# Pacing of the FFN weight loads against the PE stream, and retiming of the RMS-norm tasks in a hand-scheduled hybrid block

A Trainium2 kernel in raw Bass for eight cores, reviewed for correctness before it was run.

## The reference

~~~python
import jax, jax.numpy as jnp
from jax import lax
import numpy as np
D_MODEL = 1024
BATCH = 2
SEQ = 8192
DEPTH = 1
N_GROUPS = 3
HEADS_PER_GROUP = 4
HEAD_DIM = 128
DILATED_CONFIGS = ((128, 1), (512, 4), (2048, 16))
ATTN_WIDTH = N_GROUPS * HEADS_PER_GROUP * HEAD_DIM
ATTN_OUT = HEADS_PER_GROUP * HEAD_DIM
CONV_WIDTH = D_MODEL
CONV_K = 3
D_FF = 2816
EPS = 1e-6
N_MOD = 9
IN_SIZES = (ATTN_WIDTH, ATTN_WIDTH, ATTN_WIDTH, CONV_WIDTH, CONV_WIDTH, CONV_WIDTH, D_MODEL, D_MODEL)
IN_WIDTH = sum(IN_SIZES)
IN_SPLITS = tuple(int(s) for s in np.cumsum(IN_SIZES)[:-1])
kernel_name = "hybrid_dilated_attn_shortconv_macaron_adaln"
def rms_norm(x, g):
    x32 = x.astype(jnp.float32)
    y = x32 * lax.rsqrt(jnp.mean(x32 * x32, axis=-1, keepdims=True) + EPS)
    return (y * g.astype(jnp.float32)).astype(x.dtype)
def modulate(h, shift, scale):
    return h * (1.0 + scale[:, None, :]) + shift[:, None, :]
def swiglu(h, w_gate, w_up, w_down):
    return (jax.nn.silu(h @ w_gate) * (h @ w_up)) @ w_down
def dilated_band_attention(q, k, v, window, dilation):
    B, S, H, E = q.shape
    nw = window // dilation
    L = S // dilation
    nb = -(-L // nw)
    Lp = nb * nw
    def to_blocks(t):
        t = t.reshape(B, L, dilation, H, E).transpose(0, 2, 3, 1, 4)
        t = jnp.pad(t, ((0, 0), (0, 0), (0, 0), (0, Lp - L), (0, 0)))
        return t.reshape(B, dilation, H, nb, nw, E)
    def with_prev(t):
        prev = jnp.pad(t[:, :, :, :-1], ((0, 0), (0, 0), (0, 0), (1, 0), (0, 0), (0, 0)))
        return jnp.concatenate([prev, t], axis=4)
    qb = to_blocks(q)
    kc = with_prev(to_blocks(k))
    vc = with_prev(to_blocks(v))
    s = jnp.einsum('brhnqe,brhnke->brhnqk', qb, kc) * (E ** -0.5)
    qi = jnp.arange(nw)
    kj = jnp.arange(2 * nw)
    rel = nw + qi[:, None] - kj[None, :]
    band = (rel >= 0) & (rel <= nw)
    key_pos = jnp.arange(nb)[:, None] * nw - nw + kj[None, :]
    mask = band[None, :, :] & (key_pos >= 0)[:, None, :]
    s = jnp.where(mask, s, -jnp.inf)
    m = jnp.max(s, axis=-1, keepdims=True)
    p = jnp.exp(s - m)
    denom = jnp.sum(p, axis=-1, keepdims=True)
    o = jnp.einsum('brhnqk,brhnke->brhnqe', p, vc) / denom
    lse = (m + jnp.log(denom))[..., 0]
    o = o.reshape(B, dilation, H, Lp, E)[:, :, :, :L].transpose(0, 3, 1, 2, 4).reshape(B, S, H, E)
    lse = lse.reshape(B, dilation, H, Lp)[:, :, :, :L].transpose(0, 3, 1, 2).reshape(B, S, H)
    return o, lse
def hybrid_mixer(h, w_in, q_norm, k_norm, conv_w, w_attn_branch, w_conv_branch, w_out):
    B, S, _ = h.shape
    proj = h @ w_in
    q, k, v, u, b_gate, c_gate, g_attn, g_conv = jnp.split(proj, IN_SPLITS, axis=-1)
    q = rms_norm(q.reshape(B, S, N_GROUPS, HEADS_PER_GROUP, HEAD_DIM), q_norm).astype(jnp.float32)
    k = rms_norm(k.reshape(B, S, N_GROUPS, HEADS_PER_GROUP, HEAD_DIM), k_norm).astype(jnp.float32)
    v = v.reshape(B, S, N_GROUPS, HEADS_PER_GROUP, HEAD_DIM).astype(jnp.float32)
    outs, lses = [], []
    for g, (window, dilation) in enumerate(DILATED_CONFIGS):
        o_g, lse_g = dilated_band_attention(q[:, :, g], k[:, :, g], v[:, :, g], window, dilation)
        outs.append(o_g)
        lses.append(lse_g)
    weights = jax.nn.softmax(jnp.stack(lses, axis=0), axis=0)
    o = jnp.einsum('gbsh,gbshe->bshe', weights, jnp.stack(outs, axis=0))
    y_attn = o.reshape(B, S, ATTN_OUT).astype(h.dtype) @ w_attn_branch
    xc = c_gate * u
    xp = jnp.pad(xc, ((0, 0), (CONV_K - 1, 0), (0, 0)))
    conv = xp[:, 0:S] * conv_w[0]
    for j in range(1, CONV_K):
        conv = conv + xp[:, j:j + S] * conv_w[j]
    y_conv = (b_gate * conv) @ w_conv_branch
    merged = jax.nn.sigmoid(g_attn) * y_attn + jax.nn.sigmoid(g_conv) * y_conv
    return merged @ w_out
def setup_inputs(seed: int = 0) -> dict:
    key = jax.random.key(seed)
    ks = jax.random.split(key, 24)
    f32 = jnp.float32
    L, D = DEPTH, D_MODEL
    def nrm(k, shape, scale):
        return jax.random.normal(k, shape, f32) * scale
    return {
        'x': nrm(ks[0], (BATCH, SEQ, D), 1.0),
        'c': nrm(ks[1], (BATCH, D), 1.0),
        'w_ada': nrm(ks[2], (L, D, N_MOD * D), 0.5 * D ** -0.5),
        'b_ada': nrm(ks[3], (L, N_MOD * D), 0.01),
        'norm_ffn1': 1.0 + nrm(ks[4], (L, D), 0.01),
        'ffn1_w_gate': nrm(ks[5], (L, D, D_FF), D ** -0.5),
        'ffn1_w_up': nrm(ks[6], (L, D, D_FF), D ** -0.5),
        'ffn1_w_down': nrm(ks[7], (L, D_FF, D), D_FF ** -0.5),
        'norm_mix': 1.0 + nrm(ks[8], (L, D), 0.01),
        'w_in': nrm(ks[9], (L, D, IN_WIDTH), D ** -0.5),
        'q_norm': 1.0 + nrm(ks[10], (L, HEAD_DIM), 0.01),
        'k_norm': 1.0 + nrm(ks[11], (L, HEAD_DIM), 0.01),
        'conv_w': nrm(ks[12], (L, CONV_K, CONV_WIDTH), CONV_K ** -0.5),
        'w_attn_branch': nrm(ks[13], (L, ATTN_OUT, D), ATTN_OUT ** -0.5),
        'w_conv_branch': nrm(ks[14], (L, CONV_WIDTH, D), CONV_WIDTH ** -0.5),
        'w_out': nrm(ks[15], (L, D, D), D ** -0.5),
        'norm_ffn2': 1.0 + nrm(ks[16], (L, D), 0.01),
        'ffn2_w_gate': nrm(ks[17], (L, D, D_FF), D ** -0.5),
        'ffn2_w_up': nrm(ks[18], (L, D, D_FF), D ** -0.5),
        'ffn2_w_down': nrm(ks[19], (L, D_FF, D), D_FF ** -0.5),
    }
def reference(x, c, w_ada, b_ada, norm_ffn1, ffn1_w_gate, ffn1_w_up, ffn1_w_down,
              norm_mix, w_in, q_norm, k_norm, conv_w, w_attn_branch, w_conv_branch, w_out,
              norm_ffn2, ffn2_w_gate, ffn2_w_up, ffn2_w_down):
    c_act = jax.nn.silu(c)
    for l in range(DEPTH):
        mod = c_act @ w_ada[l] + b_ada[l]
        sh1, sc1, gt1, sh2, sc2, gt2, sh3, sc3, gt3 = jnp.split(mod, N_MOD, axis=-1)
        h = modulate(rms_norm(x, norm_ffn1[l]), sh1, sc1)
        x = x + 0.5 * gt1[:, None, :] * swiglu(h, ffn1_w_gate[l], ffn1_w_up[l], ffn1_w_down[l])
        h = modulate(rms_norm(x, norm_mix[l]), sh2, sc2)
        x = x + gt2[:, None, :] * hybrid_mixer(h, w_in[l], q_norm[l], k_norm[l], conv_w[l],
                                               w_attn_branch[l], w_conv_branch[l], w_out[l])
        h = modulate(rms_norm(x, norm_ffn2[l]), sh3, sc3)
        x = x + 0.5 * gt3[:, None, :] * swiglu(h, ffn2_w_gate[l], ffn2_w_up[l], ffn2_w_down[l])
    return x
~~~

## The kernel before

This version passed the check below.

Parts that the change does not touch are left out, as marked.

~~~python
from contextlib import ExitStack
import numpy as np
import ml_dtypes
import concourse.bass as bass
import concourse.mybir as mybir
from concourse.bass_utils import run_bass_kernel_spmd
F32 = mybir.dt.float32
BF16 = mybir.dt.bfloat16
AF = mybir.ActivationFunctionType
ALU = mybir.AluOpType
EPS = 1e-6
D = 1024
KC = 8
DFF = 2816
T = 2048
NT = 16
INW = 9728
class Op:
    __slots__ = ("i", "eng", "fn", "deps", "chan", "chan_val", "needs_inc", "inc_val", "waits", "vc")
    def __init__(self, i, eng, fn, chan):
        self.i = i
        self.eng = eng
        self.fn = fn
        self.chan = chan
        self.chan_val = 0
        self.deps = ()
        self.needs_inc = False
        self.inc_val = 0
        self.waits = ()
        self.vc = None
class Mem:
    def __init__(self, n):
        self.n = n
        self.w = np.full(n, -1, np.int32)
        self.r = {}
class Prog:
    ENGS = ("pe", "act", "dve", "pool", "sp")
    BLK = {"pe": "tensor", "act": "scalar", "dve": "vector", "pool": "gpsimd", "sp": "sync"}
    OUTS = ("out", "accum_out")
# ... lines 40 to 46 left out
    def place(self, ap):
# ... lines 48 to 68 left out
        return got
    def op(self, eng, name, *args, chan=None, after=(), **kw):
        fn = (name, args, kw)
        op = Op(len(self.ops), eng, fn, chan)
# ... lines 73 to 79 left out
        key = eng if chan is None else ("c", chan)
        deps = {o.i for o in after}
        is_bank = lambda nm: nm.startswith("ps") and nm[2:].isdigit()
        touched = []
        for a in ins:
# ... lines 85 to 91 left out
            if is_bank(name_):
                for k2, arr in m.r.items():
                    if k2 != key:
                        deps.add(int(arr[ix].max()))
            touched.append((m, ix, False))
        for a in outs:
            if a.tensor.name in self.untracked:
# ... lines 99 to 104 left out
            for k2, arr in m.r.items():
                deps.add(int(arr[ix].max()))
            touched.append((m, ix, True))
        for m, ix, wr in touched:
            if not wr:
# ... lines 110 to 120 left out
        if chan is not None:
# ... lines 122 to 124 left out
            if n > 1 and chan != "const":
                deps.add(self.chan_last[chan].i)
            self.chan_last[chan] = op
        dl = []
        for d in deps:
            o = self.ops[d]
            if eng == "pe" and o.eng == "pe" and o.chan is None:
                continue
            if o.chan is None:
                o.needs_inc = True
            dl.append(o)
        dl.sort(key=lambda o: -o.i)
# ... lines 137 to 139 left out
    def done(self, eng, ops):
        op = Op(len(self.ops), eng, None, None)
        for o in ops:
            if o.chan is None:
                o.needs_inc = True
        op.deps = tuple(sorted(ops, key=lambda o: -o.i))
        self.ops.append(op)
    def settle(self):
        cnt = {e: 0 for e in self.ENGS}
        known = {e: {} for e in self.ENGS}
        total = {c: 16 * n for c, n in self.chan_count.items()}
        for op in self.ops:
# ... lines 152 to 167 left out
            for k, v in waits:
                best[k] = max(best.get(k, 0), v)
            op.waits = tuple(best.items())
            if op.chan is None and op.needs_inc:
# ... lines 172 to 177 left out
    def emit(self, nc):
        self.settle()
        with ExitStack() as st:
            sems = {("e", e): st.enter_context(nc.semaphore("s_" + e)) for e in self.ENGS}
            for i, c in enumerate(self.chan_count):
                sems[("c", c)] = st.enter_context(nc.semaphore("c_%d" % i))
# ... lines 184 to 201 left out
class Task:
    def __init__(self, gen, ready):
        self.gen = gen
        self.ready = ready
        self.done = False
class Lanes:
    def __init__(self, P):
        self.P = P
        self.lanes = {}
        self.hold = 0.0
    def spawn(self, lane, gen, delay=0.0):
        t = Task(gen, self.P.t + delay)
        self.lanes.setdefault(lane, []).append(t)
        return t
    def step(self, lane):
# ... lines 217 to 221 left out
        except StopIteration:
            t.done = True
            q.pop(0)
    def tick(self):
# ... lines 226 to 239 left out
def build_nc():
    nc = bass.Bass("TRN2", target_bir_lowering=False)
    def din(name, shape, dt=F32):
        return nc.dram_tensor(name, list(shape), dt, kind="ExternalInput").ap()
# ... lines 244 to 252 left out
    bcol_d = din("bcol", [128, 9 * KC])
    f1 = (din("ffn1_w_gate", [D, DFF]), din("ffn1_w_up", [D, DFF]), din("ffn1_w_down", [DFF, D]))
    f2 = (din("ffn2_w_gate", [D, DFF]), din("ffn2_w_up", [D, DFF]), din("ffn2_w_down", [DFF, D]))
    win_d = din("w_in", [D, INW])
# ... lines 257 to 261 left out
    out_d = nc.dram_tensor("out", [128, NT, D], F32, kind="ExternalOutput").ap()
    x1s_d = nc.dram_tensor("x1s", [128, NT, D], F32).ap()
    h2s_d = nc.dram_tensor("h2s", [128, KC, T], BF16).ap()
    P = Prog()
# ... lines 266 to 268 left out
    L = Lanes(P)
    st = ExitStack()
    sb = lambda name, shape, dt: st.enter_context(nc.sbuf_tensor(name, list(shape), dt))
    A = sb("A", [128, 32768], BF16)
    B = sb("B", [128, 16384], BF16)
    C = sb("C", [128, 16384], BF16)
    Dw = sb("Dw", [128, 24576], BF16)
    E = sb("E", [128, 8192], BF16)
    ident = sb("ident_s", [128, 128], BF16)
    masks = sb("masks_s", [128, 6, 128], BF16)
    ones_bf = sb("ones_s", [128, 128], BF16)
    gtrows = sb("gtrows", [128, 3, D], BF16)
    cols = sb("cols", [128, 64], F32)
    gcols = sb("gcols_s", [128, 3 * KC], F32)
    qk = sb("qk_s", [128, 4], F32)
    cw = sb("cw_s", [128, KC, 3], F32)
    hm = sb("hm_s", [128, 2], F32)
    cact = sb("cact", [128, KC], F32)
    cactb = sb("cactb", [128, KC], BF16)
    bcol = sb("bcol_s", [128, 9 * KC], F32)
    crep = sb("crep", [128, KC, 128], BF16)
    ssb = sb("ssb", [128, 5 * NT], F32)
    rstd = sb("rstd", [128, 5 * NT], F32)
    mhalf = sb("mhalf", [128, 4], F32)
    h2t = sb("h2t", [128, KC, 2], BF16)
    xch = sb("xch", [128, 4], F32)
    pss = [st.enter_context(nc.psum_tensor("ps%d" % i, [128, 512], F32)) for i in range(8)]
    psb = lambda i: pss[i][:].bitcast(BF16)
    xbuf = A[:].bitcast(F32).rearrange("p (n d) -> p n d", n=NT)
    hT = B[:].rearrange("p (k t) -> p k t", k=KC)
    def mm(out, lhsT, rhs, start, stop):
        cols_ = 1
        for _, c in list(rhs.ap)[1:]:
            cols_ *= c
        P.t += max(cols_ / 2400.0, 0.027)
        return P.op("pe", "matmul", out, lhsT=lhsT, rhs=rhs, start=start, stop=stop)
    def turn(out, in_, chan):
        return P.op("sp", "dma_start_transpose", out=out, in_=in_, chan=chan)
    act = lambda **kw: P.op("act", "activation", **kw)
    tt = lambda eng="dve", **kw: P.op(eng, "tensor_tensor", **kw)
    ts = lambda eng="dve", **kw: P.op(eng, "tensor_scalar", **kw)
    stt = lambda **kw: P.op("dve", "scalar_tensor_tensor", **kw)
    cp = lambda **kw: P.op("dve", "tensor_copy", **kw)
    def tr(out, in_):
        P.t += 0.056
        return P.op("pe", "transpose", out=out, in_=in_, identity=ident[:])
    P.op("sp", "dma_start", out=cact[:], in_=cT_d, chan="c0")
    for i in range(4):
        P.op("sp", "dma_start", out=xbuf[:, i, :], in_=xh_d[:, i, :], chan=("x0", i))
    for dst, src in ((ident[:], ident_d), (gcols[:], gcol_d), (bcol[:], bcol_d), (hm[:], hm_d),
                     (qk[:, 0:2], qk_d), (cw[:], cw_d), (masks[:], masks_d)):
        P.op("sp", "dma_start", out=dst, in_=src, chan="const")
    def load_x(src_d, tg):
        P.op("pool", "dma_start", out=xbuf[:, 4 * tg:4 * tg + 4, :], in_=src_d[:, 4 * tg:4 * tg + 4, :], chan=("xg", tg))
    def wide_load(dst, src, chan):
        return P.op("pool", "dma_start", out=dst, in_=src.rearrange("(k p) n -> p k n", p=128), chan=chan)
    slots = [Dw[:, s * 12288:(s + 1) * 12288] for s in range(2)]
    def slot_views(s):
        b = slots[s]
        return (b[:, 0:4096].rearrange("p (k n) -> p k n", k=KC), b[:, 4096:8192].rearrange("p (k n) -> p k n", k=KC),
                b[:, 8192:12288].rearrange("p (j n) -> p j n", j=4))
    SV = [slot_views(s) for s in range(2)]
    def load_gu(w, s, j0, nj):
        n = nj * 128
        for q in range(4):
            for j, nm in ((0, "wg"), (1, "wu")):
                yield from quiet()
                wide_load(SV[s][j][:, 2 * q:2 * q + 2, 0:n], w[j][q * 256:(q + 1) * 256, j0 * 128:j0 * 128 + n], (nm, s, q))
                yield 3.4
    def load_d(w, s, j0, nj):
        for j in range(nj):
            yield from quiet()
            wide_load(SV[s][2][:, j:j + 1, :], w[2][(j0 + j) * 128:(j0 + j + 1) * 128, :], ("wd", s, j))
            yield 3.4
    def run(gen):
        for _ in gen:
            pass
    def quiet():
        while P.t < L.hold:
            yield L.hold - P.t
    PIECES = [(0, 4), (4, 4), (8, 2), (10, 4), (14, 4), (18, 4)]
    hid = [b.rearrange("p (j t) -> p j t", j=4) for b in (E[:, 0:2048], E[:, 2048:4096], C[:, 4096:6144], C[:, 6144:8192])]
    sgb = [E[:, 4096 + i * 1024:4096 + (i + 1) * 1024].bitcast(F32) for i in range(2)]
    brow = E[0:1, 6144:7168]
    stage = [C[:, 4096 + i * 2048:4096 + (i + 1) * 2048].rearrange("p (k n) -> p k n", k=KC) for i in range(2)]
    class Flat:
        def __init__(self, ap):
            self.full = ap
            self.shape = lambda x: x
            self.parts = [(ap, 0, KC)]
    class Folded:
        def __init__(self, ap):
            self.full = ap
            self.shape = lambda x: x.rearrange("p (a q) -> p a q", a=2)
            self.parts = [(ap[:, 0, :], 0, 4), (ap[:, 1, :], 4, KC)]
    xn_a = [Flat(C[:, 12288 + i * 1024:12288 + (i + 1) * 1024]) for i in range(4)]
    xn_b = [Flat(C[:, i * 1024:(i + 1) * 1024]) for i in range(4)]
    xn_c = [[Flat(Dw[:, o + i * 1024:o + (i + 1) * 1024]) for i in range(4)] for o in (7168, 3072)]
    xn_h = lambda tb: [Folded(hT[:, 2 * i:2 * i + 2, tb * 512:(tb + 1) * 512]) for i in range(4)]
    hss = [C[:, o:o + 4096].rearrange("p (k t) -> p k t", k=KC) for o in (8192, 4096)]
# ... lines 369 to 371 left out
    for half in range(2):
        c = slice(half * 512, (half + 1) * 512)
        for j in range(2):
            wide_load(blk[j][:, :, c], wada_d[:, j * D + half * 512:j * D + (half + 1) * 512], ("blk", j, half))
    for half in range(2):
        c = slice(half * 256, (half + 1) * 256)
        for j, nm in ((0, "wg"), (1, "wu")):
            wide_load(SV[0][j][:, :, c], f1[j][:, c], (nm, "s", half))
        load_x(xh_d, 1 + half)
    P.op("dve", "memset", ones_bf[:], 1.0)
    P.op("dve", "memset", mhalf[:], -0.5)
    P.op("dve", "memset", ssb[:], 0.0)
    P.op("dve", "memset", cols[:, 56:57], EPS)
    P.op("dve", "memset", cols[:, 57:58], 128 * EPS)
    act(out=cact[:], in_=cact[:], func=AF.Silu)
    cp(out=cactb[:], in_=cact[:])
    for k in range(KC):
        ts(out=crep[:, k, :], in0=ones_bf[:], scalar1=cact[:, k:k + 1], scalar2=None, op0=ALU.mult)
    def mod_chunk(j, c4, w, pb=7):
        role, li = j % 3, j // 3
        if role == 2:
            for k in range(KC):
                mm(pss[pb][:, 0:256], crep[:, k, :], w[:, k, :], k == 0, False)
            mm(pss[pb][:, 0:256], ones_bf[0:1, :], brow[:, c4 * 256:(c4 + 1) * 256], False, True)
            ts(out=gtrows[:, li, c4 * 256:(c4 + 1) * 256], in0=pss[pb][:, 0:256], scalar1=0.5, scalar2=None, op0=ALU.mult)
            return
        c = 2 * c4
        for kc in range(2):
            for k in range(KC):
                mm(pss[pb][:, kc:kc + 1], w[:, k, kc * 128:(kc + 1) * 128], cactb[:, k:k + 1], k == 0, k == KC - 1)
        if role == 0:
            tt(out=cols[:, 16 * li + 8 + c:16 * li + 10 + c], in0=pss[pb][:, 0:2], in1=bcol[:, j * KC + c:j * KC + c + 2], op=ALU.add)
        else:
            tt(out=cols[:, 48 + c:50 + c], in0=pss[pb][:, 0:2], in1=bcol[:, j * KC + c:j * KC + c + 2], op=ALU.add)
            stt(out=cols[:, 16 * li + c:16 * li + c + 2], in0=cols[:, 48 + c:50 + c], scalar=1.0,
                in1=gcols[:, li * KC + c:li * KC + c + 2], op0=ALU.add, op1=ALU.mult)
    def mod_task(j):
        if j % 3 == 2:
            P.op("pool", "dma_start", out=brow, in_=bada_d[j * D:(j + 1) * D].rearrange("(o n) -> o n", o=1), chan="brow")
        for c4 in range(4):
            w = stage[c4 % 2]
            wide_load(w, wada_d[:, j * D + c4 * 256:j * D + (c4 + 1) * 256], ("stage", c4 % 2))
            if c4 % 2 == 1:
                yield 24.0
                mod_chunk(j, c4 - 1, stage[0])
                yield 1.0
                mod_chunk(j, c4, stage[1])
                yield 1.0
    def sumsq(tg, xns, ss, i):
        c0 = ss * NT + 4 * tg
        act(out=xns[i].full, in_=xns[i].shape(xbuf[:, 4 * tg + i, :]), func=AF.Square, accum_out=ssb[:, c0 + i:c0 + i + 1])
    def roots(tg, ss):
        c0 = ss * NT + 4 * tg
        ts(out=rstd[:, c0:c0 + 4], in0=ssb[:, c0:c0 + 4], scalar1=1.0 / D, scalar2=EPS, op0=ALU.mult, op1=ALU.add)
        tt("pool", out=rstd[:, c0:c0 + 4], in0=rstd[:, c0:c0 + 4], in1=mhalf[:], op=ALU.pow)
    def scaled(tg, xns, ss, i, other):
        c0 = ss * NT + 4 * tg
        x, r = xns[i].shape(xbuf[:, 4 * tg + i, :]), rstd[:, c0 + i:c0 + i + 1]
        if i % 2 and other == "act":
            act(out=xns[i].full, in_=x, func=AF.Identity, scale=r)
        else:
            ts(other if i % 2 else "pool", out=xns[i].full, in0=x, scalar1=r, scalar2=0.0, op0=ALU.mult, op1=ALU.add)
    def modulated(out, in_, c, acol, scol, eng):
        a, b = cols[:, acol + c:acol + c + 1], cols[:, scol + c:scol + c + 1]
        if eng == "act":
            return act(out=out, in_=in_, func=AF.Identity, scale=a, bias=b)
        else:
            return ts(eng, out=out, in0=in_, scalar1=a, scalar2=b, op0=ALU.mult, op1=ALU.add)
    class Norm:
        def __init__(self, lane, delay, tg, xns, ss, acol, scol, mid=None, post=None, dst=None, hurry=False, settle=11.0,
                     before=None):
            self.tail = None
            self.main = L.spawn(lane, self.head(lane, tg, xns, ss, acol, scol, mid, post, dst, hurry, settle, before), delay)
        def head(self, lane, tg, xns, ss, acol, scol, mid, post, dst, hurry, settle, before):
            if dst is None:
                dst = hT[:, :, tg * 512:(tg + 1) * 512]
            for i in range(4):
                sumsq(tg, xns, ss, i)
                if i % 2:
                    yield 1.0
            if before is not None:
                before()
            roots(tg, ss)
            L.hold = max(L.hold, P.t + 8.0)
            for i in range(4):
                scaled(tg, xns, ss, i, "dve" if hurry else "pool")
                for ap, k0, k1 in xns[i].parts:
                    turn(dst[:, k0:k1, i * 128:(i + 1) * 128], ap, ("tr", i))
            if mid is not None:
                mid()
            self.tail = L.spawn(lane + "t", self.rest(acol, scol, post, dst, hurry), settle)
        def rest(self, acol, scol, post, dst, hurry):
            for c in range(KC):
                m = modulated(dst[:, c, :], dst[:, c, :], c, acol, scol, "dve")
                if c in (2, 5) and not hurry:
                    yield 1.0
            if post is not None:
                yield 3.0
                post(m)
        def finish(self):
            L.finish(self.main)
            L.finish(self.tail)
    def norm_pe(tg, xns, ss, acol, scol):
        for i in range(4):
            sumsq(tg, xns, ss, i)
            if i % 2:
                yield 1.5
        roots(tg, ss)
        yield 1.5
        for i in range(4):
            scaled(tg, xns, ss, i, "act")
# ... lines 483 to 492 left out
    def gu(u, js):
        wg, wu, _ = SV[u.s]
        tk = slice(u.tg * 512, (u.tg + 1) * 512)
        for j in js:
# ... lines 497 to 501 left out
            for k in range(KC):
                mm(pss[2 + pg][:], wu[:, k, j * 128:(j + 1) * 128], hT[:, k, tk], k == 0, k == KC - 1)
            tt(out=hid[u.hb][:, j, :], in0=pss[2 + pg][:], in1=sgb[pg], op=ALU.mult)
            L.tick()
    dctr = [0]
    def down(u, each=None):
        wd = SV[u.s][2]
        for t in range(4):
            n = 4 * u.tg + t
            for hf in range(2):
                pa = 4 + dctr[0] % 3
                dctr[0] += 1
                cs = slice(hf * 512, (hf + 1) * 512)
                for j in range(u.nj):
                    mm(pss[pa][:], hid[u.hb][:, j, t * 128:(t + 1) * 128], wd[:, j, cs], j == 0, j == u.nj - 1)
                tt(out=xbuf[:, n, cs], in0=pss[pa][:], in1=xbuf[:, n, cs], op=ALU.add)
                L.tick()
            if each is not None:
                each(n)
    class Unit:
        pass
    def scale_task(s, nj, gi):
        wd = SV[s][2]
        for j in range(nj):
            tt(out=wd[:, j, :], in0=wd[:, j, :], in1=gtrows[:, gi, :], op=ALU.mult)
            yield 2.5
    def ffn(passes, pre, post, head=None, flip=0, gates=None, each=None, late=None):
        seq = []
        for pi, (w, gi) in enumerate(passes):
            for q, (j0, nj) in enumerate(PIECES):
                seq.append((pi, q, w, gi, j0, nj))
        units, ups, downs = [], {}, {}
        for p, (pi, q, w, gi, j0, nj) in enumerate(seq):
            for tg in range(4):
                u = Unit()
                u.p, u.pi, u.q, u.tg, u.s, u.nj, u.hb, u.gi = p, pi, q, tg, (p + flip) % 2, nj, len(units) % 2 + (2 if gates is not None and p == 0 and tg >= 2 else 0), gi
                units.append(u)
        def load(p, what):
            if p >= len(seq):
                return
            pi, q, w, gi, j0, nj = seq[p]
            s = (p + flip) % 2
            if what == 0:
                ups[p] = L.spawn("up", load_gu(w, s, j0, nj))
                if p == 0:
                    L.finish(ups[p])
            else:
                now = load_d(w, s, j0, nj)
                if p == 0:
                    run(now)
                def both():
                    yield from now
                    yield 20.0
                    yield from scale_task(s, nj, gi)
                downs[p] = L.spawn("down", both())
        if head is not None:
            head(load)
        def opening():
            for u in units[0:4]:
                pre(u)
                if u.tg < 3:
                    gu(u, range(u.nj))
                else:
                    gu(u, range(2))
                    gates()
                    load(1, 0)
                    load(1, 1)
                    gu(u, range(2, u.nj))
            load(2, 0)
            for u in units[0:3]:
                down(u)
            L.finish(ups[1])
            pre(units[4])
            gu(units[4], [0])
            down(units[3])
            load(2, 1)
        for i, u in enumerate(units):
# ... lines 579 to 582 left out
            if i == 0:
                pre(u)
                gu(u, [0])
            gu(u, range(1, u.nj))
            if i == 2 and late is not None:
                late(load)
            if u.tg == 3:
                load(u.p + 2, 0)
            if i + 1 < len(units):
                if units[i + 1].tg == 0 and units[i + 1].p in ups:
                    L.finish(ups[units[i + 1].p])
                pre(units[i + 1])
                gu(units[i + 1], [0])
            if u.tg == 0 and u.p in downs:
                L.finish(downs[u.p])
            down(u, each if u.p == len(seq) - 1 else None)
            if u.tg == 3:
                load(u.p + 2, 1)
            if u.q == len(PIECES) - 1:
                post(u)
    n1 = {}
    for i in range(4):
        sumsq(0, xn_b, 0, i)
    roots(0, 0)
    for i in range(4):
        scaled(0, xn_b, 0, i, "act")
    for i in range(4):
        for c in range(KC):
            tr(psb(c // 2)[:, (4 * (c % 2) + i) * 128:(4 * (c % 2) + i + 1) * 128], xn_b[i].parts[0][0][:, c * 128:(c + 1) * 128])
    for half in range(2):
        for c4 in (2 * half, 2 * half + 1):
            for j in range(2):
                mod_chunk(j, c4, blk[j][:, :, c4 * 256:(c4 + 1) * 256], 6 + j)
        for c in range(4 * half, 4 * half + 4):
            modulated(hT[:, c, 0:512], psb(c // 2)[:, (c % 2) * 512:(c % 2 + 1) * 512], c, 0, 8, "dve" if c % 2 else "act")
    load_x(xh_d, 3)
    wide_load(blk[2], wada_d[:, 2 * D:3 * D], "blk2")
    P.op("pool", "dma_start", out=brow, in_=bada_d[2 * D:3 * D].rearrange("(o n) -> o n", o=1), chan="brow")
    run(load_d(f1, 0, *PIECES[0]))
    n1[0, 0] = None
    n1[0, 1] = L.spawn("n1", norm_pe(1, xn_b, 0, 0, 8), 6.5)
    n1[0, 2] = L.spawn("n1", norm_pe(2, xn_b, 0, 0, 8))
    n1[0, 3] = L.spawn("n1", norm_pe(3, xn_b, 0, 0, 8))
    def gates():
        for c4 in range(4):
            mod_chunk(2, c4, blk[2][:, :, c4 * 256:(c4 + 1) * 256], 7 - c4 % 2)
        run(scale_task(0, 4, 0))
        for j in (3, 4):
            L.spawn("mod", mod_task(j), 70.0 if j == 3 else 0.0)
    n2 = {}
    def pre(u):
        if u.q == 0:
            if (u.pi, u.tg) not in n1:
                L.finish(n2[0, u.tg].main)
            if u.pi == 1:
                n1[1, u.tg].finish()
            elif u.tg > 0:
                L.finish(n1[0, u.tg])
            if (u.pi, u.tg) == (1, 3):
                n2[0, 3].finish()
                for j in (5, 6, 7, 8):
                    L.spawn("mod", mod_task(j))
                L.spawn("mod", fetch_h2h())
    def post(u):
        tg = u.tg
        tk = slice(tg * 512, (tg + 1) * 512)
        if u.pi == 0:
            def before():
                if tg >= 2:
                    n2[0, tg - 2].finish()
            def mid():
                load_x(xo_d, tg)
                n1[1, tg] = Norm("n1", 11.0, tg, xn_b, 2, 0, 8)
            def put(m):
                P.op("pool", "dma_start", out=h2s_d[:, :, tk], in_=hss[tg % 2], chan=("h2s", tg))
            n2[0, tg] = Norm("n2", 1.5, tg, xn_a, 1, 16, 24, mid, put, hss[tg % 2], False, 15.0, before)
        else:
            P.op("pool", "dma_start", out=x1s_d[:, 4 * tg:4 * tg + 4, :], in_=xbuf[:, 4 * tg:4 * tg + 4, :], chan=("x1s", tg))
            n2[1, tg] = Norm("n2", 0.0 if tg == 3 else 1.5, tg, xn_c[tg % 2], 3, 16, 24, None, None, None, tg == 3, 8.0 if tg == 3 else 11.0)
    h2h = C[:].rearrange("p (b k t) -> p b k t", b=4, k=KC)
    def fetch_h2h():
        for tb in range(4):
            yield from quiet()
            load_h2h(tb)
            yield 8.0
    def load_h2h(tb):
        P.op("pool", "dma_start", out=h2h[:, tb], in_=h2s_d[:, :, tb * 512:(tb + 1) * 512], chan=("h2h", tb))
    ring = [[Dw[:, s * 3072 + i * 1024:s * 3072 + (i + 1) * 1024].rearrange("p (k n) -> p k n", k=KC) for i in range(3)]
            for s in range(3)]
    win_v = win_d.rearrange("(k p) n -> p k n", p=128)
    ring_q = []
    GS = (2, 1, 0)
    order = [(g, h) for h in range(4) for g in GS]
    for (g, h) in order:
        ix = (g * 4 + h) * 128
        ring_q.append([3072 + ix, ix, 1536 + ix])
    for fc in range(KC):
        ring_q.append([4608 + fc * 128, 6656 + fc * 128, 5632 + fc * 128])
    ring_n = [0]
    def ring_load():
        i = ring_n[0]
        if i < len(ring_q):
            ring_n[0] += 1
            for j, c0 in enumerate(ring_q[i]):
                P.op("pool", "dma_start", out=ring[i % 3][j], in_=win_v[:, :, c0:c0 + 128], chan=("rg", i % 3, j))
    def post_all(u):
        post(u)
        if u.pi == 1 and u.tg == 0:
            ring_load()
    ffn([(f1, 0), (f1, 0)], pre, post_all, None, 0, gates)
    oc = [A[:, 8192 + tb * 6144:8192 + (tb + 1) * 6144] for tb in range(4)]
    oT = [o[:, 0:2048].rearrange("p (h t) -> p h t", h=4) for o in oc]
# ... lines 695 to 699 left out
    VT = Dw[:, 12288:16384]
# ... lines 701 to 704 left out
    rrb = [Dw[:, 9216 + i * 1024:9216 + (i + 1) * 1024].bitcast(F32) for i in range(2)]
    tt(out=qk[:, 2:3], in0=qk[:, 0:1], in1=qk[:, 1:2], op=ALU.mult)
    MT = {key: E[:, o:o + 512] for key, o in (((2, 2), 0), ((1, 1), 512), ((1, 0), 1024), ((0, 1), 6176), ((0, 0), 6688))}
    def mask_tables():
        for (g, nh), m in MT.items():
            for bi in range(2):
                ts(out=m[:, bi * 128:(bi + 1) * 128], in0=masks[:, 2 * g, :],
                   scalar1=(hm[:, 1:2] if bi < nh else 1.0), scalar2=None, op0=ALU.mult)
                cp(out=m[:, (2 + bi) * 128:(3 + bi) * 128], in_=masks[:, 2 * g + 1, :])
    def own_dst(flat, g, tb):
# ... lines 715 to 731 left out
    NH = {0: 1, 1: 4, 2: 16}
    pctr, qctr, tctr = [0], [0], [0]
    fins = [None]
    def proj(w, rhs, ncols, kind, dst, shape):
        pb = 0
        if kind != "v":
# ... lines 738 to 741 left out
        if kind == "v":
            cp(out=dst, in_=shape(pss[pb][:, 0:ncols]))
            new = None
        else:
# ... lines 746 to 749 left out
            def new():
                mm(pss[4][:, 0:ncols], ones_bf[:], sq[:, 0:ncols], True, True)
                act(out=rr[:, 0:ncols], in_=pss[4][:, 0:ncols], func=AF.Ln, scale=(1.0 if kind == "q" else 1.0 / 128),
                    bias=(cols[:, 57:58] if kind == "q" else cols[:, 56:57]))
                act(out=rr[:, 0:ncols], in_=rr[:, 0:ncols], func=AF.Exp, scale=-0.5)
                def put():
                    if kind == "q":
                        stt(out=dst, in0=pss[pb][:, 0:ncols], scalar=qk[:, 2:3], in1=rr[:, 0:ncols], op0=ALU.mult, op1=ALU.mult)
                    else:
                        tt(out=dst, in0=shape(pss[pb][:, 0:ncols]), in1=shape(rr[:, 0:ncols]), op=ALU.mult)
                return put
        flush()
# ... lines 762 to 778 left out
    def keys_of(g, qb):
        cur = 16 + qb
        if g == 2:
            return qb, True, cur
        if g == 1:
            return (qb // 4, True, cur) if qb % 4 == 0 else (cur - 1, False, cur)
        return (0, True, cur) if qb == 0 else (cur - 1, False, cur)
    def canon(buf, g, s):
        if g == 2:
# ... lines 788 to 793 left out
    def attend(g, h, Q, K, Vb):
        first, last = g == GS[0], g == GS[-1]
        def scores(s):
            p, pt = pss[5 + s % 2], PTs[s % 4]
            nh = 0
            for bi in range(2):
                prev, halo, cur = keys_of(g, 2 * s + bi)
                nh += halo
                for kbi, kb in ((0, prev), (1, cur)):
                    c = slice((2 * kbi + bi) * 128, (2 * kbi + bi + 1) * 128)
                    mm(p[:, c], K[:, kb * 128:(kb + 1) * 128], q_block(Q, g, 2 * s + bi), True, True)
            act(out=pt, in_=p[:], func=AF.Exp)
            tt("pool", out=pt, in0=pt, in1=MT[g, nh], op=ALU.mult)
            tt("pool", out=PSs[s % 4], in0=pt[:, 0:256], in1=pt[:, 256:512], op=ALU.add)
        def pv(s):
            pt = PTs[s % 4]
            for bi in range(2):
                prev, halo, cur = keys_of(g, 2 * s + bi)
                for kbi, kb in ((0, prev), (1, cur)):
                    mm(pss[7][:, bi * 128:(bi + 1) * 128], Vb[:, kb, :], pt[:, (2 * kbi + bi) * 128:(2 * kbi + bi + 1) * 128],
                       kbi == 0, kbi == 1)
            mm(pss[7][:, 256:512], ones_bf[:], PSs[s % 4], True, True)
            for buf, o in ((num, 0), (den, 256)):
                d, sh = canon(buf, g, s)
                if first:
                    cp(out=d, in_=sh(pss[7][:, o:o + 256]))
                else:
                    tt(out=d, in0=sh(pss[7][:, o:o + 256]), in1=d, op=ALU.add)
        yield 1.6
        for s in range(11):
# ... lines 824 to 827 left out
            yield 1.6
        if last:
            for tb in range(4):
                c = slice(tb * 512, (tb + 1) * 512)
                act(out=den[:, c], in_=den[:, c], func=AF.Ln)
                act(out=den[:, c], in_=den[:, c], func=AF.Exp, scale=-1.0)
                tt(out=oT[tb][:, h, :], in0=num[:, c], in1=den[:, c], op=ALU.mult)
                yield 1.6
    atts, ready = [], []
    for i, (g, h) in enumerate(order):
# ... lines 838 to 851 left out
        def halo(kind, gr, g=g, w={"v": wv, "k": wk}, K=K):
            rhs, n, dst, sh = gr
            return lambda: proj(w[kind], rhs, n, kind, dst(VT if kind == "v" else K), sh)
        hg = halo_groups(g)
        if i == 0:
# ... lines 857 to 877 left out
        if i == 0:
            hq = h2h.rearrange("p b k (n q) -> p b k n q", n=4)
            cp(out=h2t[:], in_=hq[:, 3, :, 2:4, 127])
            mask_tables()
        ready.append(lambda g=g, h=h, Q=Q, K=K, Vb=Vb: atts.append(L.spawn("att", attend(g, h, Q, K, Vb))))
    flush()
    flush()
    for a in ready:
        a()
    wg_all = C[:].rearrange("p (o k n) -> p o k n", o=2, k=KC)
    wide_load(wg_all[:, 0], win_d[:, 7680:8704], "wga")
    wide_load(wg_all[:, 1], win_d[:, 8704:9728], "wgc")
    xc = E[:, 0:4128].bitcast(F32).rearrange("p (n q) -> p n q", n=16)
    ctmp = [E[:, 4128 + i * 1024:4128 + (i + 1) * 1024].bitcast(F32) for i in range(2)]
    caccs = [A[:, i * 4096:(i + 1) * 4096].bitcast(F32).rearrange("p (n q) -> p n q", n=16) for i in range(2)]
    cctr = [0]
    def conv_uc(fc, s):
        wu_, wc_ = ring[s][0], ring[s][1]
        for tb in range(4):
# ... lines 897 to 907 left out
            tt(out=xc[:, 4 * tb:4 * tb + 4, 1:129], in0=pss[i2][:].rearrange("p (n q) -> p n q", n=4),
               in1=ctmp[i2].rearrange("p (n q) -> p n q", n=4), op=ALU.mult)
        for w, c in ((wu_, 0), (wc_, 2)):
            for k in range(KC):
                mm(pss[2 + cctr[0] % 2][:, c:c + 2], w[:, k, :], h2t[:, k, :], k == 0, k == KC - 1)
        ph = pss[2 + cctr[0] % 2]
        act(out=xch[:, 0:2], in_=ph[:, 2:4], func=AF.Copy)
        stt(out=xc[:, 14:16, 0], in0=ph[:, 0:2], scalar=hm[:, 1:2], in1=xch[:, 0:2], op0=ALU.mult, op1=ALU.mult)
    def conv_taps(fc, tb):
        ca = caccs[fc % 2]
        w0, w1, w2 = cw[:, fc, 0:1], cw[:, fc, 1:2], cw[:, fc, 2:3]
        a, b = ((0, 6), (6, 10), (10, 14), (14, 16))[tb]
        ts(out=ca[:, a:b, :], in0=xc[:, a:b, 1:129], scalar1=w2, scalar2=None, op0=ALU.mult)
        a1, a0 = max(a, 1), max(a, 2)
        parts = [(ca[:, a1:b, :], xc[:, a1 - 1:b - 1, 1:129], w1), (ca[:, a0:b, :], xc[:, a0 - 2:b - 2, 1:129], w0)]
        if tb == 0:
            parts += [(ca[:, 0, :], xc[:, 15, 0:128], w1), (ca[:, 0:2, :], xc[:, 14:16, 0:128], w0)]
        for o, x, w in parts:
            stt(out=o, in0=x, scalar=w, in1=o, op0=ALU.mult, op1=ALU.add)
    def conv_b(fc, s):
        ca = caccs[fc % 2]
        for tb in range(4):
            pb = 4 + tb
            for k in range(KC):
                mm(pss[pb][:], ring[s][2][:, k, :], hT[:, k, tb * 512:(tb + 1) * 512], k == 0, k == KC - 1)
            tt(out=cvT[tb][:, fc, :], in0=pss[pb][:], in1=ca[:, 4 * tb:4 * tb + 4, :].rearrange("p n q -> p (n q)"), op=ALU.mult)
            L.tick()
    n_att = len(order)
    L.finish(atts[n_att - 2])
    for fc in range(KC):
        conv_uc(fc, (n_att + fc) % 3)
        if fc == 0:
            L.finish(atts[n_att - 1])
            wab = Dw[:, 12288:16384].rearrange("p (h n) -> p h n", h=4)
            wcb = Dw[:, 16384:24576].rearrange("p (k n) -> p k n", k=KC)
            wide_load(wab, wab_d, "wab")
            wide_load(wcb, wcb_d, "wcb")
        if fc >= 1:
            conv_b(fc - 1, (n_att + fc - 1) % 3)
# ... lines 947 to 950 left out
    wout = E[:].rearrange("p (k n) -> p k n", k=KC)
    wide_load(wout, wout_d, "wout")
    mTs = [Dw[:, i * 4096:(i + 1) * 4096].rearrange("p (k t) -> p k t", k=KC) for i in range(2)]
    tab = [Dw[:, 8192 + i * 1024:8192 + (i + 1) * 1024].bitcast(F32) for i in range(4)]
    def load_x1(tg):
        P.op("pool", "dma_start", out=xbuf[:, 4 * tg:4 * tg + 4, :], in_=x1s_d[:, 4 * tg:4 * tg + 4, :], chan=("xg", tg))
    def scale_out():
        for k in range(KC):
            tt(out=wout[:, k, :], in0=wout[:, k, :], in1=gtrows[:, 1, :], op=ALU.mult)
            yield 2.0
    load_x1(0)
    sc_out = L.spawn("scale", scale_out(), 25.0)
    rot = [0]
    def bank():
        rot[0] += 1
        return pss[rot[0] % 7]
    def wout_group(n, hf):
# ... lines 968 to 970 left out
        for k in range(KC):
            mm(p[:], m[:, k, (n % 4) * 128:(n % 4 + 1) * 128], wout[:, k, cs], k == 0, k == KC - 1)
        tt(out=xbuf[:, n, cs], in0=p[:], in1=xbuf[:, n, cs], op=ALU.add)
    n3 = {}
    def spawn_n3(tg):
# ... lines 976 to 1076 left out
_NC_CACHE = {}
# ... lines 1078 to 1088 left out
~~~

## The change

The change spreads the FFN weight DMAs more evenly over the matmul stream. Each prefetch after a stage's first piece now waits for the most recently emitted matmul, so the Pool queue cannot run ahead and crowd out the transposes and activation loads. The quiet window that a norm opens for its transposes grows from 8 to 14 µs, and the first norm of the second FFN pass starts and settles later. The small mean-plus-epsilon step of the norm moves from the Vector engine to Pool, next to the `pow` that consumes it.

~~~diff
--- before.py
+++ after.py
@@ -8,8 +8,9 @@
 BF16 = mybir.dt.bfloat16
 AF = mybir.ActivationFunctionType
 ALU = mybir.AluOpType
 EPS = 1e-6
+HOLD = 14.0
 D = 1024
 KC = 8
 DFF = 2816
 T = 2048
@@ -300,9 +301,10 @@
         cols_ = 1
         for _, c in list(rhs.ap)[1:]:
             cols_ *= c
         P.t += max(cols_ / 2400.0, 0.027)
-        return P.op("pe", "matmul", out, lhsT=lhsT, rhs=rhs, start=start, stop=stop)
+        P.last = P.op("pe", "matmul", out, lhsT=lhsT, rhs=rhs, start=start, stop=stop)
+        return P.last
     def turn(out, in_, chan):
         return P.op("sp", "dma_start_transpose", out=out, in_=in_, chan=chan)
     act = lambda **kw: P.op("act", "activation", **kw)
     tt = lambda eng="dve", **kw: P.op(eng, "tensor_tensor", **kw)
@@ -319,27 +321,29 @@
                      (qk[:, 0:2], qk_d), (cw[:], cw_d), (masks[:], masks_d)):
         P.op("sp", "dma_start", out=dst, in_=src, chan="const")
     def load_x(src_d, tg):
         P.op("pool", "dma_start", out=xbuf[:, 4 * tg:4 * tg + 4, :], in_=src_d[:, 4 * tg:4 * tg + 4, :], chan=("xg", tg))
-    def wide_load(dst, src, chan):
-        return P.op("pool", "dma_start", out=dst, in_=src.rearrange("(k p) n -> p k n", p=128), chan=chan)
+    def wide_load(dst, src, chan, after=()):
+        return P.op("pool", "dma_start", out=dst, in_=src.rearrange("(k p) n -> p k n", p=128), chan=chan, after=after)
     slots = [Dw[:, s * 12288:(s + 1) * 12288] for s in range(2)]
     def slot_views(s):
         b = slots[s]
         return (b[:, 0:4096].rearrange("p (k n) -> p k n", k=KC), b[:, 4096:8192].rearrange("p (k n) -> p k n", k=KC),
                 b[:, 8192:12288].rearrange("p (j n) -> p j n", j=4))
     SV = [slot_views(s) for s in range(2)]
-    def load_gu(w, s, j0, nj):
+    def here(paced):
+        return (P.last,) if paced else ()
+    def load_gu(w, s, j0, nj, paced=True):
         n = nj * 128
         for q in range(4):
             for j, nm in ((0, "wg"), (1, "wu")):
                 yield from quiet()
-                wide_load(SV[s][j][:, 2 * q:2 * q + 2, 0:n], w[j][q * 256:(q + 1) * 256, j0 * 128:j0 * 128 + n], (nm, s, q))
+                wide_load(SV[s][j][:, 2 * q:2 * q + 2, 0:n], w[j][q * 256:(q + 1) * 256, j0 * 128:j0 * 128 + n], (nm, s, q), here(paced))
                 yield 3.4
-    def load_d(w, s, j0, nj):
+    def load_d(w, s, j0, nj, paced=True):
         for j in range(nj):
             yield from quiet()
-            wide_load(SV[s][2][:, j:j + 1, :], w[2][(j0 + j) * 128:(j0 + j + 1) * 128, :], ("wd", s, j))
+            wide_load(SV[s][2][:, j:j + 1, :], w[2][(j0 + j) * 128:(j0 + j + 1) * 128, :], ("wd", s, j), here(paced))
             yield 3.4
     def run(gen):
         for _ in gen:
             pass
@@ -421,9 +425,9 @@
         c0 = ss * NT + 4 * tg
         act(out=xns[i].full, in_=xns[i].shape(xbuf[:, 4 * tg + i, :]), func=AF.Square, accum_out=ssb[:, c0 + i:c0 + i + 1])
     def roots(tg, ss):
         c0 = ss * NT + 4 * tg
-        ts(out=rstd[:, c0:c0 + 4], in0=ssb[:, c0:c0 + 4], scalar1=1.0 / D, scalar2=EPS, op0=ALU.mult, op1=ALU.add)
+        ts("pool", out=rstd[:, c0:c0 + 4], in0=ssb[:, c0:c0 + 4], scalar1=1.0 / D, scalar2=EPS, op0=ALU.mult, op1=ALU.add)
         tt("pool", out=rstd[:, c0:c0 + 4], in0=rstd[:, c0:c0 + 4], in1=mhalf[:], op=ALU.pow)
     def scaled(tg, xns, ss, i, other):
         c0 = ss * NT + 4 * tg
         x, r = xns[i].shape(xbuf[:, 4 * tg + i, :]), rstd[:, c0 + i:c0 + i + 1]
@@ -451,9 +455,9 @@
                     yield 1.0
             if before is not None:
                 before()
             roots(tg, ss)
-            L.hold = max(L.hold, P.t + 8.0)
+            L.hold = max(L.hold, P.t + HOLD)
             for i in range(4):
                 scaled(tg, xns, ss, i, "dve" if hurry else "pool")
                 for ap, k0, k1 in xns[i].parts:
                     turn(dst[:, k0:k1, i * 128:(i + 1) * 128], ap, ("tr", i))
@@ -541,13 +545,13 @@
                 return
             pi, q, w, gi, j0, nj = seq[p]
             s = (p + flip) % 2
             if what == 0:
-                ups[p] = L.spawn("up", load_gu(w, s, j0, nj))
+                ups[p] = L.spawn("up", load_gu(w, s, j0, nj, p > 0))
                 if p == 0:
                     L.finish(ups[p])
             else:
-                now = load_d(w, s, j0, nj)
+                now = load_d(w, s, j0, nj, p > 0)
                 if p == 0:
                     run(now)
                 def both():
                     yield from now
@@ -617,9 +621,9 @@
             modulated(hT[:, c, 0:512], psb(c // 2)[:, (c % 2) * 512:(c % 2 + 1) * 512], c, 0, 8, "dve" if c % 2 else "act")
     load_x(xh_d, 3)
     wide_load(blk[2], wada_d[:, 2 * D:3 * D], "blk2")
     P.op("pool", "dma_start", out=brow, in_=bada_d[2 * D:3 * D].rearrange("(o n) -> o n", o=1), chan="brow")
-    run(load_d(f1, 0, *PIECES[0]))
+    run(load_d(f1, 0, *PIECES[0], False))
     n1[0, 0] = None
     n1[0, 1] = L.spawn("n1", norm_pe(1, xn_b, 0, 0, 8), 6.5)
     n1[0, 2] = L.spawn("n1", norm_pe(2, xn_b, 0, 0, 8))
     n1[0, 3] = L.spawn("n1", norm_pe(3, xn_b, 0, 0, 8))
@@ -651,9 +655,9 @@
                 if tg >= 2:
                     n2[0, tg - 2].finish()
             def mid():
                 load_x(xo_d, tg)
-                n1[1, tg] = Norm("n1", 11.0, tg, xn_b, 2, 0, 8)
+                n1[1, tg] = Norm("n1", 20.0, tg, xn_b, 2, 0, 8, settle=16.0)
             def put(m):
                 P.op("pool", "dma_start", out=h2s_d[:, :, tk], in_=hss[tg % 2], chan=("h2s", tg))
             n2[0, tg] = Norm("n2", 1.5, tg, xn_a, 1, 16, 24, mid, put, hss[tg % 2], False, 15.0, before)
         else:
~~~

## The check

The check is the build for the chip, then a run in the instruction-level simulator with its race detector on. The run must end, and the outputs must be finite and agree with the reference within bounds. The ways it can end:

A. it passes
B. a data race: two accesses to the same memory (SBUF, PSUM or DRAM) that nothing orders, a PSUM bank conflict among them
C. a semaphore race: a wait that different increments can meet, or an increment or clear that is not ordered with a wait and can change what the wait sees
D. deadlock or hang: instructions wait on each other for ever, whether the build finds the cycle, the simulator stops, or the run times out
E. NaN or inf turns up in an output or on the way
F. wrong values: finite, but they differ from the reference by more than the check allows
G. a read of memory that was never written or still holds another tile's data, or an access out of bounds
H. the build refuses the kernel: no space, an operand or instruction that the hardware rules do not allow, or a check of the builder such as low-precision accumulation
I. the chip stops the program with an error

## The review, before the run

**New ordering edges.** `here` returns `(P.last,)`, and `mm` sets `P.last` on every matmul. The generator evaluates it after `quiet()`, so it names an op already in `P.ops`. `op` starts from `deps = {o.i for o in after}`, marks the PE op `needs_inc`, and `settle` numbers increments in program order. Every dependency still points backwards and each engine's stream follows list order. A paced DMA blocking the Pool queue therefore cannot form a cycle.

The increment may sit on a matmul in the middle of an accumulation group. This is harmless, because the Trainium skill's TensorE page says matmuls complete in program order. The first paced call is `load(1, 0)` in `opening`, long after the first matmul, so `P.last` exists.

**Arguments.** `load_d(f1, 0, *PIECES[0], False)` expands to `(w, s, 0, 4, False)`. `load_gu(w, s, j0, nj, p > 0)` matches its signature. `Norm(..., settle=16.0)` uses an existing keyword. No channel name is added, so the semaphore count is unchanged.

**`roots` on Pool.** ScalarE writes `ssb` through `accum_out`, Pool reads it, and Pool then rewrites `rstd` in place. The Trainium skill's GPSIMD page warns that consecutive Pool instructions are not ordered across its cores. Here `op` skips only PE-to-PE dependencies, so Pool-to-Pool ones are kept, as for the existing `pow` followed by a Pool `scaled`. Each partition also reads only its own value. `tensor_scalar` on Pool is already used in `scaled`. Both operands are fp32 in SBUF, and the arithmetic is unchanged.

**Buffers whose program order moves.** `n1[1, tg]` starts later, but `pre` calls `n1[1, u.tg].finish()` before pass 1 reads `hT`. Its destination block is free, since it is spawned after the last pass-0 `gu` of that group. `xn_b` (C 0:4096) is reused by successive heads, and no head yields between `scaled` and `turn`. `fetch_h2h` overwrites all of C only after `n1[1, 3]` and `n2[0, 3]` are finished. Modulation tasks 3 and 4 do not use `quiet()` and end well before the pass-0 norms.

**Longer hold against forced finishes.** `quiet()` loops on `while P.t < L.hold`, and stepping a generator does not advance `P.t`. A forced finish inside a hold could therefore spin at build time.
- A four-tile unit costs about 20.5 µs of `P.t`: 64 gate/up matmuls and 32 down matmuls at 0.213 µs.
- `ups[6]` is spawned about 30 µs before the first pass-0 `post`. It needs 8 × 3.4 = 27 µs, so it is done before any hold.
- `ups[7]` is spawned about 51 µs after that `post` and finished at about 133 µs. Holds from the n2 and n1 heads cover most of the time up to about 112 µs. If `n1[1, 3]` is forced in `pre` at about 113 µs, the hold ends at 127 µs, which is still before 133 µs.
- `downs[6]` issues its four loads before the holds. `downs[7]` is needed after about 143 µs.
- In the last FFN, `pre(units[3])` may force a norm. The next `L.finish(ups[1])` comes about 20.4 µs later, which exceeds 14.
- The first `run(load_d(...))` sees `L.hold` equal to 0.

**Least trust.** The place to doubt is `run(now)` for `p == 0` in the last FFN. Its `head` callback is not shown, and a norm hold set 8 to 14 µs earlier would make that loop spin. The likely design issues those loads when the merge weights free their slot, before the last norm, but no visible line proves it.

**Other areas.** PSUM banks, shapes and dtypes are unchanged, and cross-engine bank reads still get dependencies through `is_bank`. Weight slots remain guarded by tracked write-after-read edges, to which the new edge only adds.

A 86%, B 2%, C 1%, D 5%, E 1%, F 3%, G 1%, H 1%, I 0%.

Forecast: A.

## The result

The version passed the check. It also gave the right result on a Trainium2 chip.

## Why

**The new edges point backwards.** The new `mm` stores each matmul in `P.last`. `load_gu` and `load_d` call `here(paced)` only when the generator is stepped, after `yield from quiet()`. The op named is therefore already in the program when the DMA is recorded.

`op` takes it through `deps = {o.i for o in after}`. Because the matmul has no channel, `o.needs_inc = True` marks it to signal. The PE work before that matmul cannot depend on a DMA recorded after it, so a Pool queue stopped at the wait closes no cycle. A scheme that named a matmul still to be emitted could have closed one, if that matmul read the weights being loaded. Not run.

The first FFN call has 12 pieces. Eleven are paced, giving 11 × 8 = 88 gate and up loads. A pass holds 22 column blocks, so 44 − 4 = 40 down loads are paced. The edges only add order. The write-after-read edges that protect the weight slots remain.

**The unpaced calls agree with the signatures.** `run(load_d(f1, 0, *PIECES[0], False))` expands to five positional arguments. With the default `True`, it would have waited for a prologue matmul from `mod_chunk`, which already exists. By the code, that slip would only have added a wait. Not run.

**`roots` is now two Pool instructions.** The first writes `rstd[:, c0:c0 + 4]` and the second reads and rewrites it. `op` drops only a dependency that satisfies `eng == "pe" and o.eng == "pe"`, so the edge between two Pool ops is kept. Widening that test to every engine would have removed it. Not run.

ScalarE's write of `ssb` through `accum_out` is an output like any other to the tracker. Operands, immediates and formula stay the same. The printed calls pass `ss` from 0 to 3, so their slices end by 3·16 + 12 + 4 = 64, inside the 80 columns of `ssb` and `rstd`.

**The norms move later, but their readers force them.** `n1[1, tg]` now has a delay of 20.0 and `settle=16.0`. For pass 1, `pre` calls `n1[1, u.tg].finish()`, which finishes the main task and then the tail, before `gu` reads `hT`. For a norm not yet created, the guard `if (u.pi, u.tg) not in n1` first finishes the task that creates it. Had the code trusted the delay alone, `gu` could have been recorded before the tail's modulation and read unmodulated columns. Not run.

`fetch_h2h` overwrites all of `C`. It is spawned only after `n1[1, 3]` and `n2[0, 3]` are finished, so the later timing does not let it pass the norms' scratch in `C`.

**The longer hold.** `quiet()` loops on `while P.t < L.hold`. A consumer such as `run` that ignores the yielded delay would spin inside a hold. The build ended and the simulator finished, so no forced finish met an endless wait in this schedule.

**What stays open.** The bodies of `finish` and `tick` and most of `step` are among the lines left out, and so is the last FFN's `head` callback. Whether every hold had expired before each forced finish, or whether `finish` gets past a hold by itself, is not settled. How close a larger `HOLD` would come to trouble is not run. No timing is shown, so any gain from the pacing is also open.

## On a chip

The Trainium skill's "GPSIMD Engine Reference" says the Pool cores are not held in step, so a read of another core's partitions can be stale without a wait. Here the two steps of `roots` use the same partitions and, by the code of `op`, keep their dependency, and the chip run gave the right result. How long the pacing waits last on the chip rests on nothing shown.

## The review in hindsight

The forecast was right. The deciding step was that the generator evaluates `here` "after `quiet()`, so it names an op already in `P.ops`", which makes every new dependency point backwards. The check that only PE-to-PE dependencies are dropped settled the move of `roots` to Pool.

One step was weaker than it read. "stepping a generator does not advance `P.t`" holds for `run` over `load_gu` and `load_d`, whose bodies are printed, but was applied to `L.finish`, whose body is left out. The microsecond margins for `ups[7]`, `downs[7]` and the last FFN rest on that reading and on lane rules not shown, so they are estimates. The review did say that `run(now)` in the last FFN was proved by no visible line. The finished build closed that doubt, though it does not tell by which mechanism.

## What to carry to other kernels

When a change adds pacing edges to a hand-scheduled kernel, check when the edge's source is read: a source already recorded at that moment keeps dependencies pointing backwards. When a step moves to another engine, check that the tracker keeps the same-engine edge to its neighbour, since the Pool cores do not order consecutive instructions among themselves. When a delay or quiet window grows, look for readers that force the delayed task before use, and for any loop that waits on modelled time without advancing it.
